# A change to a kernel

A Trainium2 kernel in Tile. Each change is traced through the code before it is run; then its result is given, and at the end why.

## The inputs

From the reference program:

~~~python
D_MODEL = 1024
BATCH = 1
SEQ = 1024
DEPTH = 1
N_META = 16
SSM_WIDTH = D_MODEL // 2
SSM_GROUP = 16
SSM_GROUPS = SSM_WIDTH // SSM_GROUP
SSM_STATE = 64
MLSTM_WIDTH = D_MODEL // 2
MLSTM_HEADS = 4
MLSTM_HEAD_DIM = MLSTM_WIDTH // MLSTM_HEADS
MLSTM_CHUNK = 64
QK_CONV = 4
FFN_DIM = 2816
FFN_CONV = 3
NORM_EPS = 1e-6
PAD_LOG_INPUT_GATE = -1e4
IN_WIDTHS = (SSM_WIDTH, MLSTM_WIDTH, MLSTM_WIDTH, MLSTM_WIDTH, MLSTM_WIDTH, MLSTM_HEADS, MLSTM_HEADS, D_MODEL, D_MODEL)
IN_SPLITS = tuple(int(s) for s in np.cumsum(IN_WIDTHS)[:-1])
N_IN = int(sum(IN_WIDTHS))
HEAD_DIM = 64
D_MIX = D_MODEL
RWKV_WIDTH = D_MIX // 2
ATTN_WIDTH = D_MIX - RWKV_WIDTH
RWKV_HEADS = RWKV_WIDTH // HEAD_DIM
ATTN_HEADS = ATTN_WIDTH // HEAD_DIM
W_LORA = max(32, int(round(1.8 * RWKV_WIDTH ** 0.5 / 32)) * 32)
A_LORA = max(32, int(round(1.8 * RWKV_WIDTH ** 0.5 / 32)) * 32)
G_LORA = max(32, int(round(0.6 * RWKV_WIDTH ** 0.8 / 32)) * 32)
ATTN_COLS = 3 * ATTN_WIDTH
def setup_inputs(seed=0):
    out = dict(first_inputs(seed))
    for name, value in second_inputs(seed + 1).items():
        if name != "x":
            out[name + "_2"] = value
    return out
def setup_inputs(seed=0):
    import zlib
    import numpy as np
    out = dict(_drawn_inputs(seed))
    spreads = {}
    factors = {}
    for name, (base, spread) in spreads.items():
        noise = np.random.default_rng([zlib.crc32(name.encode()), seed]).standard_normal(out[name].shape)
        drawn = base * np.exp(spread * noise) if base else spread * noise
        out[name] = jnp.asarray(drawn.astype(out[name].dtype))
    for name, factor in factors.items():
        out[name] = (out[name] * factor).astype(out[name].dtype)
    return out
~~~

## The kernel

This version passes the check below. Parts that the changes do not touch are left out, as marked.

~~~python
import math
from contextlib import ExitStack, contextmanager
import concourse.bass as bass
import concourse.tile as tile
from concourse import mybir
from concourse._compat import with_exitstack
F32 = mybir.dt.float32
F32R = mybir.dt.float32r
I32 = mybir.dt.int32
AF = mybir.ActivationFunctionType
ALU = mybir.AluOpType
AX = mybir.AxisListType
PSUM = bass.MemoryType.PSUM
DRAM = bass.MemoryType.DRAM
P = 128
D = 1024
KD = 8
NM = 16
T1 = 1040
T2 = 1024
# ... lines 21 to 29 left out
NT = 256
NC = NT // 32
# ... lines 32 to 37 left out
class Build:
    def __init__(self, ctx, tc, I, out, dbg=None):
        self.tc, self.nc, self.I, self.out, self.dbg = tc, tc.nc, I, out, dbg or {}
# ... lines 41 to 43 left out
        self.wp = ctx.enter_context(tc.tile_pool(name="wp", bufs=2))
# ... lines 45 to 62 left out
        self.pp = ctx.enter_context(self.tc.tile_pool(name="ps", bufs=1, space=PSUM))
# ... lines 64 to 67 left out
    def slot(self, shape, dtype=F32, name="s", tag="S"):
        if tag in self.turn:
            self.turn[tag] ^= 1
            tag += "ab"[self.turn[tag]]
        pool, n = self.tags[tag]
        return pool.tile(shape, dtype, tag=tag, name=self.nm(name), bufs=n)
# ... lines 74 to 84 left out
    def small(self, shape, dtype=F32, tag="t", bufs=None):
        return self.sm.tile(shape, dtype, tag=tag, name=self.nm(tag), bufs=bufs)
# ... lines 87 to 93 left out
    def dram(self, shape, name="d"):
        n = self.nm(name)
        return self.dr.tile(shape, F32, tag=n, name=n)
# ... lines 97 to 100 left out
    def dma(self, out, in_):
        self.nc.sync.dma_start(out=out, in_=in_)
    def tt(self, o, a, b, op, eng=None):
        (eng or self.nc.vector).tensor_tensor(out=o, in0=a, in1=b, op=op)
    def ts(self, o, a, s1, op0, s2=None, op1=None, eng=None):
        kw = {} if op1 is None else {"op1": op1}
        (eng or self.nc.vector).tensor_scalar(out=o, in0=a, scalar1=s1, scalar2=s2, op0=op0, **kw)
    def stt(self, o, a, s, b, op0, op1):
        self.nc.vector.scalar_tensor_tensor(out=o, in0=a, scalar=s, in1=b, op0=op0, op1=op1)
    def act(self, o, a, f, **kw):
        self.nc.scalar.activation(o, a, f, **kw)
    def split(self, src, shape, name="hl", hi_eng="act", tag=("XH", "XL")):
# ... lines 113 to 116 left out
    def split_to(self, hi, lo, src, hi_eng="act"):
# ... lines 118 to 125 left out
        raw = self.wp.tile([P, kt, m], F32, tag="wraw", name=self.nm("wraw"))
# ... lines 127 to 130 left out
        hi = self.wp.tile([P, kt, m], F32R, tag="whi", name=self.nm("whi"))
# ... lines 132 to 134 left out
    def wcol(self, src, c0, m, gain=None):
# ... lines 136 to 138 left out
        nc.tensor.matmul(ps, a[0], b[0], start=start, stop=False)
        nc.tensor.matmul(ps, a[0], b[1], start=False, stop=False)
        nc.tensor.matmul(ps, a[1], b[0], start=False, stop=stop)
# ... lines 142 to 151 left out
        self.ident = self.cst([P, P], name="ident")
# ... lines 153 to 190 left out
            st = self.wp.tile([P, P], F32, tag="wraw", name=self.nm("pst"))
# ... lines 192 to 206 left out
        for name, src, n in specs:
# ... lines 208 to 224 left out
    def rstd(self, ps, w, n, out=None):
# ... lines 226 to 239 left out
    def square_acc(self, acc, src, j, a, b, scale=1.0):
        if j == 0:
            self.act(acc[:, a:b], src, AF.Square, scale=scale)
        else:
            sq = self.small([P, 512], tag="sq", bufs=self.nsq)[:, :b - a]
            self.act(sq, src, AF.Square, scale=scale)
            self.tt(acc[:, a:b], acc[:, a:b], sq, ALU.add, eng=self.nc.gpsimd)
    def square_sum(self, ps, src, start, stop, scale=1.0):
        sq = self.small([P, 512], tag="sq", bufs=self.nsq)[:, :src.shape[1]]
        self.act(sq, src, AF.Square, scale=scale)
        self.add_sums(ps, sq, start, stop)
    def rstd_chunk(self, out, acc, a, b, n):
        ps = self.sums_ps()
        self.add_sums(ps, acc[:, a:b], True, True)
        self.rstd(ps, b - a, n, out[:, a:b])
    def load_x(self):
# ... lines 256 to 260 left out
        for i, (a, b) in enumerate(TOK):
            t = self.slot([P, D], name="xn", tag="Y" if i < 8 else "U")
            src = self.I["meta_tokens"] if i == 0 else self.I["x"][0, a - NM:b - NM, :]
            self.dma(out=t[:b - a, :], in_=src)
            nat.append(t)
        for g in range(3):
            toks = TOK[3 * g:3 * g + 3]
            g0, g1 = toks[0][0], toks[-1][1]
            for k in range(KD):
# ... lines 270 to 278 left out
                else:
                    sq = self.small([P, 512], tag="sq", bufs=self.nsq)[:, :g1 - g0]
# ... lines 281 to 318 left out
        self.tt(a, ib, rhi.unsqueeze(2).to_broadcast(sh), ALU.mult, eng=g)
        self.tt(b, ib, rlo.unsqueeze(2).to_broadcast(sh), ALU.mult, eng=g)
        self.tt(t, a, b, ALU.add, eng=g)
# ... lines 322 to 325 left out
        self.tt(a, a, b, ALU.add, eng=g)
        self.ts(a, a, 3.1415925, ALU.min, -3.1415925, ALU.max, eng=g)
        self.act(sin, a, AF.Sin, scale=sgn[:, 0:1])
        self.stt(a, a, -1.0, a, ALU.mult, ALU.max)
        self.act(cos, a, AF.Sin, scale=-1.0, bias=self.hpi[:, 0:1])
    def ssm_params(self):
        nc, I, g = self.nc, self.I, self.nc.gpsimd
        G = 32
# ... lines 334 to 341 left out
        ps = self.q_ps([P, 2, G])
# ... lines 343 to 348 left out
        self.dma(out=dt, in_=I["ssm_log_dt"].to_broadcast([P, G]))
        self.exp_small(dt, dt, [P, G])
        r, la, th, nr, ni, zr, zi, den, t0 = self.pack([G] * 9, "sp", "T")
# ... lines 352 to 356 left out
        ais, ain, _ = (v9(t) for t in pk[1])
# ... lines 358 to 404 left out
        self.tt(self.bb, b1, zrb, ALU.mult, eng=g)
        self.tt(bt, b2, zib, ALU.mult, eng=g)
        self.tt(self.bb, self.bb, bt, ALU.add, eng=g)
        self.tt(self.bb2, b2, zrb, ALU.mult, eng=g)
        self.tt(bt, b1, zib, ALU.mult, eng=g)
        self.tt(self.bb2, self.bb2, bt, ALU.subtract, eng=g)
# ... lines 411 to 416 left out
        cs = self.slot([P, 4, 2, 2, 64], name="cs")
# ... lines 418 to 487 left out
        self.dma(out=du, in_=us)
# ... lines 489 to 507 left out
        self.tt(sw, sw, sin, ALU.mult, eng=g)
        self.tt(z, z, sw, ALU.add, eng=g)
# ... lines 510 to 515 left out
        self.tt(sw, sw, sin, ALU.mult, eng=g)
# ... lines 517 to 527 left out
        self.dma(out=dy, in_=sw)
# ... lines 529 to 545 left out
        self.dma(out=dst[:, 14:], in_=t[:, 14:])
# ... lines 547 to 558 left out
        for _ in range(3):
# ... lines 560 to 562 left out
    def values(self):
# ... lines 564 to 566 left out
        ps = self.q_ps([P, 9, 2])
# ... lines 568 to 577 left out
        for half in range(2):
# ... lines 579 to 586 left out
            for i, (a, b) in enumerate(TOK):
# ... lines 588 to 594 left out
                self.ts(self.v[i][:nt, 2 * half:2 * half + 2, P:], rc[:nt, i, 0:1].unsqueeze(1).to_broadcast([nt, 2, 1]),
# ... lines 596 to 598 left out
    def gate_math(self):
# ... lines 600 to 605 left out
        bg = self.small([P, 8], tag="bg", bufs=1)
        self.dma(out=bg, in_=self.I["b_gates"].to_broadcast([P, 8]))
        bb = lambda i: bg[:, i:i + 4].unsqueeze(1).to_broadcast(sh)
# ... lines 609 to 625 left out
        ps = self.q_ps([P, 2, n])
# ... lines 627 to 632 left out
        nc.tensor.transpose(pt, fl(c), self.ident)
        cm, mr = (self.small([n, P], tag=t, bufs=1) for t in ("cm", "mr"))
        ct = self.small([n, P], tag="ct", bufs=1)
        nc.vector.tensor_copy(ct, pt)
        nc.vector.tensor_tensor_scan(out=cm, data0=ct, data1=ct, initial=NEG, op0=ALU.max, op1=ALU.max)
        pr = self.q_ps([1, n])
        nc.tensor.transpose(pr, cm[:, P - 1:P], self.ident[:n, :n])
        row = self.small([1, 3, 9, 4], tag="row", bufs=1)
        cx, nx, pv = row[:, 0], row[:, 1], row[:, 2]
        nc.vector.tensor_copy(fl(cx), pr)
        self.tt(nx, cx, blast[:1], ALU.add)
        nc.gpsimd.memset(pv[:, 0, :], 0.0)
        t9 = self.small([1, 4, 9], tag="t9", bufs=1)
# ... lines 646 to 656 left out
        mc = self.small([n, 1], tag="mc", bufs=1)
        nc.vector.tensor_copy(mc, pc[:, :1])
        self.ts(mr, cm, mc[:, 0:1], ALU.max)
        dm = self.dram([9, 4, P], "dm")
        self.dma(out=dm.rearrange("n h t -> (n h) t"), in_=mr)
        pn = self.q_ps([P, n])
        nc.tensor.transpose(pn, mr, self.ident[:n, :n])
# ... lines 664 to 667 left out
        self.act(floor, floor, AF.Exp, scale=-1.0)
# ... lines 669 to 673 left out
    def conv_qk(self, j, j0, dst):
        s = 0.5 if j < 4 else 0.5 * 128.0 ** -0.5
        wt = lambda t: self.wqk[:, 8 * t + j:8 * t + j + 1]
        w = self.wcol(self.I["w_in"][0], j0, P, self.par["g_mix_pre"])
# ... lines 678 to 685 left out
        self.act(th, c, AF.Tanh, scale=0.5 / s)
        self.stt(c, th, 1.0, c, ALU.add, ALU.mult)
        self.dma(out=dst, in_=c)
    def mlstm_head(self, h):
        nc, g = self.nc, self.g
        qT, kT = (self.slot([P, T1], name="qk", tag="U") for _ in range(2))
        self.dma(out=qT, in_=self.dq[0, h])
        self.dma(out=kT, in_=self.dq[1, h])
        mb = self.slot([P, T1], name="mb", tag="T")
        self.dma(out=mb[:, :16], in_=g["dm"][0:1, h, 0:16].to_broadcast([P, 16]))
        self.dma(out=mb[:, 16:].rearrange("p (n t) -> p n t", t=P),
                 in_=g["dm"][1:, h, :].unsqueeze(0).to_broadcast([P, 8, P]))
        pT = self.slot([P, T1], name="pT")
        qs = self.slot([P, T1], name="qs")
        for i, (a, b) in enumerate(TOK):
            nt = b - a
            self.stt(pT[:nt, a:b], mb[:nt, a:b], g["c"][:nt, i, h:h + 1], self.mpos[:nt, :nt], ALU.subtract, ALU.max)
            self.act(qs[:, a:b], mb[:, a:b], AF.Exp, scale=-1.0, bias=g["mp"][:, i, h:h + 1])
        self.act(pT[:16, :16], pT[:16, :16], AF.Exp, scale=-1.0)
        self.act(pT[:, 16:], pT[:, 16:], AF.Exp, scale=-1.0)
        self.tt(qs, qs, qT, ALU.mult, eng=nc.gpsimd)
        kn = self.slot([P, 8, P], name="kn")
        for lo, hi in ((0, 1), (1, 5), (5, 9)):
# ... lines 709 to 712 left out
            for i in range(lo, hi):
                a, b = TOK[i]
                nc.tensor.matmul(ps[:nt, i - lo, :], kT[:, a:b], qT[:, a:b], start=True, stop=True)
                if i < 8:
                    nc.tensor.transpose(pk[:nt, i - lo, :], kT[:, a:b], self.ident)
# ... lines 718 to 720 left out
            self.tt(kn[:nt, lo:lo + m, :], pk[:nt, :m],
                    g["ws"][:nt, lo:lo + m, h:h + 1].to_broadcast([nt, m, P]), ALU.mult)
        hv = [self.slot([P, 5, 129], name="hv"), self.slot([P, 4, 129], name="hv")]
        hvi = lambda i: hv[i // 5][:, i % 5]
        ss, r, f, t0 = (self.small([P, 9], tag=t) for t in ("ss", "rr", "ff", "t0"))
# ... lines 726 to 728 left out
        for i, (a, b) in enumerate(TOK):
# ... lines 730 to 734 left out
            nc.scalar.copy(hvi(i)[:nt], ps[:nt])
            sq = self.small([P, 512], tag="sq", bufs=self.nsq)
            self.act(sq[:nt, :P], ps[:nt, :P], AF.Square, accum_out=ss[:nt, i:i + 1])
            if i < 8:
                pc = self.q_ps([P, 129])
                nc.tensor.matmul(pc, kn[:nt, i, :], self.v[i][:nt, h, :], start=True, stop=True)
                Cn = self.small([P, 129], tag="C", bufs=3)
# ... lines 742 to 751 left out
        self.tt(t0, r, r, ALU.mult)
        self.tt(t0, t0, ss, ALU.mult)
        self.ts(ss, t0, 1.0 / 128.0, ALU.mult, EPS, ALU.add)
        self.rsqrt_small(f, ss, t0)
# ... lines 756 to 759 left out
        self.dma(out=to[:, 14:], in_=self.dq[2, h][:, 14:])
        yh, yl = (self.slot([P, T1], F32R, "yb", t) for t in ("XH", "XL"))
        gh = self.par["g_head_norm"][:, h:h + 1]
        for lo, hi in ((0, 3), (3, 6), (6, 9)):
            a0, b0 = TOK[lo][0], TOK[hi - 1][1]
            ps = self.q_ps([P, b0 - a0])
            for i in range(lo, hi):
                a, b = TOK[i]
                nc.tensor.transpose(ps[:, a - a0:b - a0], hvi(i)[:b - a, :P], self.ident[:b - a, :b - a])
# ... lines 769 to 771 left out
            self.act(yh[:, a1:b0], u, AF.Copy, scale=gh)
# ... lines 773 to 775 left out
    def ssm_glu(self, ya):
        yhl = [self.split(t, [P, T1], "yg") for t in ya]
        res = []
        for j in range(4):
            w = self.wcol(self.I["w_ssm_glu"][0], j * P, P)
            t = self.slot([P, T1], name="gl", tag="T")
            self.proj(w, yhl, CHF, lambda ci, a, b, ps: self.act(t[:, a:b], ps, AF.Tanh, scale=0.5))
# ... lines 783 to 786 left out
            res.append((h, l))
        return res
    def merge_a(self, ya):
        res = []
        for j in range(KD):
# ... lines 792 to 795 left out
            res.append(t)
        return res
    def merge_b(self, ma, yb):
        res = []
        for j in range(KD):
# ... lines 801 to 811 left out
            res.append((h, l))
        return res
    def mix_out(self, mg):
        nc = self.nc
        y = [self.slot([P, T1], name="y", tag="Y") for _ in range(KD)]
        acc = self.slot([P, T1], name="acc")
        gq = self.cst([P, KD], name="gq")
        self.ts(gq, self.par["g_mix_post"], 0.25, ALU.mult)
        for j in range(KD - 2):
            def sink(ci, a, b, ps):
                nc.scalar.copy(y[j][:, a:b], ps)
# ... lines 823 to 825 left out
        self.rs = self.slot([P, T1], name="rs", tag="R")
        w = [self.wcol(self.I["w_out"][0], j * P, P) for j in (KD - 2, KD - 1)]
        def products(a, b):
            tot = self.sums_ps()
            self.add_sums(tot, acc[:, a:b], True, False)
            for j in (KD - 2, KD - 1):
                def sink(ci, a, b, ps):
                    nc.scalar.copy(y[j][:, a:b], ps)
# ... lines 834 to 836 left out
        def update(a, b, rp):
            tot = self.sums_ps()
            for j0 in range(0, KD, 3):
# ... lines 840 to 842 left out
                for j in range(j0, j0 + n):
                    if j == len(self.xh):
                        self.xh.append(self.slot([P, T1], F32R, "xh", "XH"))
                        self.xl.append(self.slot([P, T1], F32R, "xl", "XL"))
# ... lines 847 to 853 left out
        for i, (a, b) in enumerate(CHF):
            tot = update(a, b, rp[i])
            if i == 0:
                rp.append(products(*CHF[2]))
# ... lines 858 to 861 left out
    def ffn(self, x, rs, gain, w_gate, w_up, w_down, cw, cb, func, gate_chunks, up_chunks, hist, tg, tw, y=None):
        nc = self.nc
        new = y is None
        if new:
            y = [self.slot([P, T2], name="y", tag="Y") for _ in range(KD)]
        def up(f):
# ... lines 868 to 889 left out
            raw = self.wp.tile([P, KD, P], F32, tag="wraw", name=self.nm("wd"))
            self.dma(out=raw, in_=w_down[cols, :].rearrange("f (k m) -> f k m", m=P))
            wh = self.slot([P, KD, P], F32R, "wdh", tw[0])
            wl = self.slot([P, KD, P], F32R, "wdl", tw[1])
            self.split_to(wh, wl, raw)
            return (h, l), (wh, wl)
        def down(fs, first, chunks, each=None, after=None):
            for a, b in chunks:
                for j in range(KD):
# ... lines 899 to 902 left out
                    if first and new:
                        nc.scalar.copy(y[j][:, a:b], ps)
# ... lines 905 to 911 left out
    def ffn_run(self, up, down, last):
        pend = None
        for f in range(0, NF, 2):
            cur = []
            for i in range(2):
                cur.append(up(f + i))
                if i == 0 and pend:
                    down(pend, f == 2, CH2)
            pend = cur
        last(pend)
    def ffn1(self):
        nc, I, par, x0 = self.nc, self.I, self.par, NM - 2
        xs = [(h[:, x0:], l[:, x0:]) for h, l in self.x]
        sh = lambda ch: [(a - x0, b - x0) for a, b in ch]
        y, up, down = self.ffn(
            xs, self.rs[:, x0:], par["g_ffn_pre"], I["w_ffn_gate"][0], I["w_ffn_up"][0], I["w_ffn_down"][0],
            par["w_ffn_conv"], par["b_ffn_conv"], AF.Gelu_apprx_tanh, sh(CHF), [(2, 514), (514, 1026)], 2, "SSSS", "UT")
        gp = par["g_ffn_post"]
        old = self.xh, self.xl
        self.xh, self.xl = ([t[:, NM:] for t in x] for x in old)
        self.dx2 = self.dram([KD, P, T2], "dx2")
        def last(fs):
            acc = self.slot([P, T2], name="acc")
            self.rs = self.slot([P, T2], name="rs", tag="R")
# ... lines 936 to 947 left out
            for i, (a, b) in enumerate(CH2):
                tot = self.sums_ps()
                for j in range(KD):
# ... lines 951 to 957 left out
                    nc.scalar.copy(h, t)
# ... lines 959 to 962 left out
        self.ffn_run(up, down, last)
# ... lines 964 to 966 left out
    def scales(self):
        par = self.par
        hw = self.cst([P, 16], name="hw")
        self.ts(hw[:, :4], par["w0"], 0.5, ALU.mult)
        self.ts(hw[:, 4:8], par["a0"], 0.5, ALU.mult)
        self.ts(hw[:, 8:12], par["k_a"], 0.5, ALU.mult)
        self.ts(hw[:, 12:], par["k_a"], -0.5, ALU.mult, 1.0, ALU.add)
        self.w0h, self.a0h, self.ka1, self.ka0 = (hw[:, i:i + 4] for i in (0, 4, 8, 12))
        self.mixl = self.cst([32, 1], name="mixl")
        self.dma(out=self.mixl, in_=self.I["rwkv_shift_mix_2"][:, 1664:1696].rearrange("o p -> p o"))
    def constants2(self):
# ... lines 978 to 983 left out
        for r in range(0, P, 32):
            nc.vector.tensor_copy(self.mk[r:r + 32, 1, :], self.triu[:32, :32])
            self.tt(self.mk[r:r + 32, 0, :], self.triu[:32, :32], self.ident[:32, :32], ALU.subtract)
            if r % 64:
                self.ts(self.mk[r:r + 32, 0, :], self.mk[r:r + 32, 0, :], 0.5, ALU.mult)
    def lora_weights(self):
        self.reset = self.small([P, NT], tag="reset", bufs=1)
        self.nc.gpsimd.memset(self.reset, 1.0)
        self.nc.gpsimd.memset(self.reset[:, 0:NT:32], 0.0)
        lw = self.slot([96, 2, 512], F32R, "lw", "L")
        for i, nme in enumerate(("w_lora_up_2", "a_lora_up_2")):
            raw = self.slot([96, 512], name="lr", tag="V")
            for r in range(3):
                self.dma(out=raw[32 * r:32 * r + 32], in_=self.I[nme][0])
            self.nc.scalar.copy(lw[:, i], raw)
            self.tt(lw[64:96, i], raw[64:96], lw[64:96, i].bitcast(F32), ALU.subtract)
        self.lw = lw
    def out_gate(self):
        nc = self.nc
        self.dbon = self.dram([4, P, 2, T2], "dbon")
        raw = self.slot([96, 512], name="lr", tag="V")
        self.dma(out=raw, in_=self.I["g_lora_up_2"][0])
        lg = self.slot([96, 2, 512], F32R, "lg", "Y")
        self.split_to(lg[:, 0], lg[:, 1], raw)
        for a, b in CH2:
            raw = self.slot([96, 512], name="gr", tag="V")
# ... lines 1010 to 1013 left out
            for j in range(4):
                pg = self.q_ps([P, 512])
                cs = slice(j * P, j * P + P)
                self.mm3(pg, (lg[:, 0, cs], lg[:, 1, cs]), (gd[:, 0], gd[:, 1]), True, True)
                t = self.slot([P, 512], name="og", tag="V")
                self.act(t, pg, AF.Copy, scale=0.5)
                self.dma(out=self.dbon[j, :, 1, a:b], in_=t)
    def shifted(self, j0, m, mix):
        w = self.wcol(self.I["w_in_2"][0], j0, m, self.par["mix_norm_gain"])
# ... lines 1023 to 1029 left out
    def lora_in(self):
        self.dlora = self.dram([160, T2], "dlora")
        l1 = self.shifted(1536, P, self.par["mix_lora"][:, 0:1])
        self.act(l1[:32], l1[:32], AF.Tanh)
        self.act(l1[64:], l1[64:], AF.Tanh, scale=0.5)
        self.dma(out=self.dlora[:P], in_=l1)
        l2 = self.shifted(1664, 32, self.mixl[:, 0:1])
        self.act(l2, l2, AF.Tanh, scale=0.5)
        self.dma(out=self.dlora[P:], in_=l2)
    def lora_part(self, part):
        nc = self.nc
        raw = self.slot([64, NT], name="lrw", tag="V")
        self.dma(out=raw, in_=self.dlora[:64, NT * part:NT * part + NT])
        sl = self.small([96, 2, NT], F32R, tag="sl", bufs=1)
        nc.scalar.copy(sl[:32, 0], raw[:32])
        nc.scalar.copy(sl[64:96, 0], raw[:32])
        self.tt(sl[32:64, 0], raw[:32], sl[:32, 0].bitcast(F32), ALU.subtract)
        nc.scalar.copy(sl[32:64, 1], raw[32:])
        nc.scalar.copy(sl[64:96, 1], raw[32:])
        self.tt(sl[:32, 1], raw[32:], sl[32:64, 1].bitcast(F32), ALU.subtract)
        return sl
    def rkv(self, g):
        if g == 0:
            self.drkv = self.dram([3, 4, P, T2], "drkv")
            self.dyn = self.dram([T2, 4, P], "dyn")
            self.dvn = self.dram([T2, 4, P], "dvn")
        for i in range(3):
            for j in (2 * g, 2 * g + 1):
                t = self.shifted(512 * i + j * P, P, self.par["mix"][:, 4 * i + j:4 * i + j + 1])
                self.dma(out=self.drkv[i, j], in_=t)
                self.dump("p", t, lambda o: o[4 * i + j])
                if i < 2:
                    continue
                for h in range(2):
                    ps = self.bank([P, 4, P], "a")
                    for k in range(4):
                        self.nc.tensor.transpose(ps[:, k], t[:, 512 * h + 128 * k:512 * h + 128 * k + 128], self.ident)
# ... lines 1067 to 1097 stand in the diff
        rate = -0.5 * math.exp(-0.5)
        W, WI = ch(tw), ch(cs)
        self.act(tw, cs, AF.Exp, scale=rate)
# ... lines 1101 to 1108 stand in the diff
        self.ts(rn, ps, 1e-24, ALU.max)
        self.act(sq, rn, AF.Ln)
        self.act(sq, sq, AF.Exp, scale=-0.5)
# ... lines 1112 to 1142 stand in the diff
                self.tt(flat(LT[2 * q + e][64:]), ps[r],
                        self.mk[r].rearrange("p i t -> p (i t)").unsqueeze(1).to_broadcast([64, NC, 64]), ALU.mult)
        dm = self.dram([NC, 4, 32, 32], "dm")
        for h in range(4):
            self.dma(out=dm[:, h].rearrange("c s t -> s c t"), in_=LT[h][96:, :, 0, :])
        M = self.slot([P, 32, 32], name="M", tag="U")
        for i in range(4):
            self.dma(out=M[32 * i:32 * i + 32], in_=dm.rearrange("c h s t -> (c h) s t"))
        Z = self.small([P, 8, 32], tag="Z", bufs=1)
        pool.memset(Z, 0.0)
        for i in range(4):
            pool.memset(Z.rearrange("p k t -> p (k t)")[32 * i:32 * i + 32, i:256:36], -0.5)
        for s in range(31):
            k = s // 4 + 1
            n = [P, k, 31 - s]
            t = self.small([P, 256], tag="fs", bufs=1)[:, :k * (31 - s)].rearrange("p (i t) -> p i t", i=k)
            self.tt(t, Z[:, :k, s:s + 1].to_broadcast(n), M[:, s:s + 1, s + 1:].to_broadcast(n), ALU.mult, eng=pool)
            self.tt(Z[:, :k, s + 1:], Z[:, :k, s + 1:], t, ALU.subtract, eng=pool)
        dz = self.dram([NC, 4, 32, 32], "dz")
        for i in range(4):
            self.dma(out=dz.rearrange("c h (k i) t -> i (c h) k t", i=4)[i], in_=Z[32 * i:32 * i + 32])
        XT = self.small([P, NC // 4, 4, 32], tag="XT", bufs=3)
        for a in range(4):
            for k in range(NC // 4):
                self.dma(out=XT[32 * a:32 * a + 32, k], in_=dz[4 * k + a].rearrange("h s t -> s h t"))
        return LT, KH, XT, wd
    def rwkv_state(self, g, c):
        st = self.rstate.setdefault(g, {})
        if c not in st and c < T2 // 32:
            st[c] = self.small([P, 4, 64], tag=f"ST{g}", bufs=3)
            self.dma(out=st[c][64:96], in_=self.dvn[32 * c:32 * c + 32, 2 * g:2 * g + 2, :].rearrange(
                "t q (e v) -> t (q e) v", e=2))
            if c == 0:
                self.nc.gpsimd.memset(st[c][:64], 0.0)
        return st.get(c)
    def rwkv_chain(self, g, part, unit):
        nc, pool = self.nc, self.nc.gpsimd
        LT, KH, XT, wd = unit
        heads = [(h // 2, h % 2, slice(64 * (h % 2), 64 * (h % 2) + 64)) for h in range(4)]
        for c in range(NC):
            cg = NC * part + c
# ... lines 1184 to 1190 stand in the diff
            for d in range(2):
                self.rwkv_state(g, cg + d)
            S = self.rwkv_state(g, cg)
            nxt = self.rwkv_state(g, cg + 1)
            if c % 4 == 0:
                cp = self.bank([P, 2, 4, 64], f"c{g}")
                pn, pa, pu, py = cp[:64, 0], cp[64:96, 0], cp[96:, 0], cp[:, 1]
            for h in range(4):
                nc.tensor.matmul(pu[:, h], LT[h][:96, c, 0, :], S[:96, h], start=True, stop=True, tile_position=(0, 96))
            us = self.small([P, 4, 64], tag="us", bufs=2)
            nc.vector.tensor_copy(us[a:a + 32], pu)
            for h in range(4):
                nc.tensor.matmul(pa[:, h], XT[a:a + 32, k, h], us[a:a + 32, h], start=True, stop=True,
                                 tile_position=(a, 64))
            nc.vector.tensor_copy(S[96:], pa)
            if nxt is not None:
                for h in range(4):
                    nc.tensor.matmul(pn[:, h], kb[:, h], S[:, h], start=True, stop=True, tile_position=(0, 0))
                self.tt(nxt[:64].rearrange("p (q e) v -> p q e v", q=2), pn.rearrange("p (q e) v -> p q e v", q=2),
                        wd[:, :, c].unsqueeze(3).to_broadcast([64, 2, 2, 64]), ALU.mult)
            for h in range(4):
                nc.tensor.matmul(py[a:a + 32, h], LT[h][:, c, 1, :], S[:, h], start=True, stop=True,
                                 tile_position=(0, a))
            if c % 4 == 3:
                t0 = NT * part + 128 * k
                yv = self.small([P, 2, P], tag="yv", bufs=1)
                nc.scalar.copy(yv, py.rearrange("p (q e) v -> p q (e v)", q=2))
                self.dma(out=self.dyn[t0:t0 + P, 2 * g:2 * g + 2, :], in_=yv)
                for q in range(2):
                    for e in range(2):
                        self.dump("ywkv", yv[:, q, 64 * e:64 * e + 64], lambda o: o[t0:t0 + P, 4 * g + 2 * q + e])
            self.rstate[g].pop(cg)
            yield
    def rwkv(self):
# ... lines 1225 to 1243 stand in the diff
        nb = NT // P
        n = 4 * nb
        yn = self.slot([P, nb, 2, P], name="yn", tag="V")
        self.dma(out=yn, in_=self.dyn[t0:t0 + NT, 2 * g:2 * g + 2, :].rearrange("(t p) q v -> p t q v", p=P))
        y = yn.rearrange("p t q (e v) -> p (t q e) v", v=64)
        s, m, r, t = (self.small([P, n], tag=f"gn{i}", bufs=1) for i in range(4))
        nc.vector.tensor_reduce(out=s, in_=y, axis=AX.X, op=ALU.add)
        self.ts(m, s, 1.0 / 64.0, ALU.mult)
        self.tt(y, y, m.unsqueeze(2).to_broadcast([P, n, 64]), ALU.subtract)
        sq = self.slot([P, n, 64], name="sq", tag="V")
        self.act(sq, y, AF.Square)
        nc.vector.tensor_reduce(out=s, in_=sq, axis=AX.X, op=ALU.add)
        self.ts(m, s, 1.0 / 64.0, ALU.mult, 64e-5, ALU.add)
        self.rsqrt_small(r, m, t)
# ... lines 1258 to 1266 stand in the diff
            b = bon[:, 0]
            self.stt(b, ps.rearrange("p i t -> p (i t)"), par["ln_x_w"][:, j:j + 1], b, ALU.mult, ALU.add)
            self.stt(b, b, par["ln_x_b"][:, j:j + 1], bon[:, 1], ALU.add, ALU.mult)
            self.dma(out=self.dy[j][:, t0:t0 + NT], in_=b)
            self.dump("yr", b, lambda o: o[j][:, t0:t0 + NT])
    def attn_in(self):
        self.dqkv = self.dram([3, 4, P, T2], "dqkv")
        for i in range(3):
            for j in range(4):
                w = self.wcol(self.I["w_in_2"][0], 1696 + 512 * i + j * P, P, self.par["mix_norm_gain"])
                t = self.slot([P, T2], name="at", tag="T")
                self.proj(w, self.x, CH2, lambda ci, a, b, ps: self.tt(t[:, a:b], ps, self.rs[:, a:b], ALU.mult))
                self.dma(out=self.dqkv[i, j], in_=t)
            if i < 2:
                self.rotary(i)
    def rotary_tables(self):
        nc, pool = self.nc, self.nc.gpsimd
        ii = self.small([P, 4], I32, tag="ii", bufs=1)
        ff = self.small([P, 5], tag="ff", bufs=1)
# ... lines 1286 to 1293 left out
        fh = self.small([P, 1], F32R, tag="fh", bufs=1)
# ... lines 1295 to 1302 left out
        t = self.small([P, 2, P], tag="rot", bufs=1)
# ... lines 1304 to 1306 left out
    def rotary(self, i):
        rows = self.dqkv[i].rearrange("j (h d) (b t) -> b d (j h) t", h=2, t=P)
        a, b = (self.slot([P, 8, P], name="ro", tag="T") for _ in range(2))
# ... lines 1310 to 1313 left out
        self.tt(a, a, self.cos.to_broadcast([P, 8, P]), ALU.mult)
        self.tt(b, b, self.sin.to_broadcast([P, 8, P]), ALU.mult, eng=self.nc.gpsimd)
# ... lines 1316 to 1344 left out
    def attn_tiles(self):
        pool = self.nc.gpsimd
        self.kl, self.qm = ([self.slot([P, T2], F32R, n, "XHa") for _ in range(2)] for n in ("kl", "qm"))
        self.vx = [self.slot([P, 8, 2, 65], name="vx", tag="XLa") for _ in range(2)]
        for e in range(2):
            self.ts(self.kl[e][64:66], self.ones[64:66, 0:1].to_broadcast([2, T2]), 1.0, ALU.mult, eng=pool)
            pool.memset(self.vx[e][:, :, :, 64:], 1.0)
        self.dmx = self.dram([8, 2, 8, P], "dmx")
    def attn_max(self, j, e, hd):
# ... lines 1354 to 1357 left out
        qq, kk = self.slot([P, T2], F32R, "qq", "whi"), self.slot([P, T2], F32R, "kk", "wlo")
        hd[h] = qq, kk
        for i, t in ((0, qq), (1, kk)):
# ... lines 1361 to 1363 left out
            nc.scalar.copy(t, raw)
            if i == 0:
                nc.scalar.copy(qm[:64], raw[:64])
                self.tt(qq[64:], raw[64:], qq[64:].bitcast(F32), ALU.subtract, eng=pool)
            else:
                self.tt(kl[:64], raw[:64], kk[:64].bitcast(F32), ALU.subtract, eng=pool)
        mx = self.small([P, 9], tag="mx", bufs=2)
        for i in range(8):
            w = (i + 1) * P
            nch = 1 if w <= 512 else 2
            for n in range(nch):
# ... lines 1375 to 1378 left out
                nc.tensor.matmul(ps, qq[:, qs], kk[:, a:bb], start=True, stop=False)
                nc.tensor.matmul(ps, qm[:64, qs], kl[:64, a:bb], start=False, stop=True)
                nc.vector.tensor_tensor_reduce(
                    out=ps[:, :b - a], in0=ps[:, :b - a], in1=self.mask[:, (7 - i) * P + a:(7 - i) * P + b], scale=1.0,
# ... lines 1383 to 1386 left out
        nc.tensor.transpose(pt, mx[:, :8], self.ident)
        mh = self.small([8, 2, P], F32R, tag="mh", bufs=1)
        self.act(mh[:, 0], pt, AF.Copy, scale=-1.0)
        self.stt(mh[:, 1], pt, -1.0, mh[:, 0].bitcast(F32), ALU.mult, ALU.subtract)
        self.dma(out=self.dmx[h].rearrange("r i t -> i r t"), in_=mh.bitcast(F32))
        self.dma(out=qm[64:66].bitcast(F32), in_=self.dmx[h].rearrange("r i t -> r (i t)"))
    def attn_values(self, j):
        vT = self.slot([P, T2], name="vT", tag="wraw")
        self.dma(out=vT, in_=self.dqkv[2, j])
        for h in range(2):
            ps = self.bank([P, 4, P], "a")
            for i in range(4):
                b = 4 * h + i
                self.nc.tensor.transpose(ps[:, i, :], vT[:, b * P:b * P + P], self.ident)
            self.nc.scalar.copy(self.vx[j % 2][:, 4 * h:4 * h + 4, :, :64], ps.rearrange("p i (e v) -> p i e v", e=2))
    def attn_sum(self, j, e, hd):
        nc, pool = self.nc, self.nc.gpsimd
        kl, qm, vx = self.kl[e], self.qm[e], self.vx[j % 2]
        qq, kk = hd.pop(2 * j + e)
        if e == 0:
            self.attn_values(j)
            self.on = self.slot([P, 8, 2, 64], name="on", tag="XLa"), self.small([P, 2, 8, 2], tag="as", bufs=2)
        on, st = self.on
        for ch in range(2):
            po = self.bank([P, 4, 65], "a")
            b = 512 * ch + 512
            last = b // P - 1
            for k in range(last + 1):
                a = max(512 * ch, k * P)
# ... lines 1416 to 1418 left out
                nc.tensor.matmul(ps, kk[:, ks], qq[:, aa:b], start=True, stop=False)
# ... lines 1420 to 1424 left out
                self.act(pT, pT, AF.Exp, scale=0.125)
                for i in range(a // P, b // P):
                    nc.tensor.matmul(po[:, i - 4 * ch], pT[:, i * P - a:i * P - a + P], vx[:, k, e],
                                     start=k == 0 and i == 4 * ch, stop=k == last)
                if k < last:
                    yield
            bs = slice(4 * ch, 4 * ch + 4)
            nc.scalar.copy(on[:, bs, e], po[:, :, :64])
            nc.scalar.copy(st[:, 0, bs, e:e + 1], po[:, :, 64:])
# ... lines 1434 to 1437 left out
        sq = self.slot([P, 8, 2, 64], name="sqa", tag="R")
        self.act(sq, on, AF.Square)
        nc.vector.tensor_reduce(out=ss, in_=sq, axis=AX.X, op=ALU.add)
        f, t = (self.small([P, 8, 2], tag=n, bufs=2) for n in ("af", "at"))
# ... lines 1442 to 1446 left out
        self.tt(on, on, f.unsqueeze(3).to_broadcast([P, 8, 2, 64]), ALU.mult, eng=pool)
        y = self.slot([P, T2], name="yat", tag="R")
        g = self.par["attn_norm_gain"][:, j:j + 1]
        for ch in range(2):
            pb = self.bank([P, 4, P], "a")
            for i in range(4):
                nc.tensor.transpose(pb[:, i], on[:, 4 * ch + i].rearrange("p e v -> p (e v)"), self.ident)
            self.act(y[:, 512 * ch:512 * ch + 512], pb.rearrange("p i t -> p (i t)"), AF.Copy, scale=g)
        self.dump("yattn", y, lambda o: o[j])
        self.dma(out=self.dy[4 + j], in_=y)
    def attn(self):
# ... lines 1458 to 1460 left out
        for i in range(len(heads) + 1):
            cur, nxt = nxt, self.attn_max(*heads[i], hd) if i < len(heads) else None
            if i == 0:
                for _ in nxt:
# ... lines 1465 to 1469 left out
            for _ in cur:
                for _ in range(2 if n % 2 else 1):
# ... lines 1472 to 1474 left out
            if mx:
                for _ in mx:
                    pass
                nxt = self.attn_sum(*heads[i], hd)
    def mix_out2(self):
        nc = self.nc
        ys = []
        for j in range(KD):
            raw = self.slot([P, T2], name="yr", tag="V")
            self.dma(out=raw, in_=self.dy[j])
            ys.append(self.split(raw, [P, T2], "ys"))
        acc = self.slot([P, T2], name="acc", tag="T")
        hs, ls, self.x3 = [], [], []
        for j in range(KD):
# ... lines 1489 to 1491 left out
            h, l = (self.slot([P, T2], F32R, "x3", "V") for _ in range(2))
# ... lines 1493 to 1499 left out
            hs.append(h)
            ls.append(l)
            self.x3.append(xr)
        self.rs = self.slot([P, T2], name="rs", tag="R")
# ... lines 1504 to 1506 left out
    def ffn2(self):
        nc, I, par = self.nc, self.I, self.par
        w = I["w_ffn_up_2"][0]
        y, up, down = self.ffn(
            self.x, self.rs, par["ffn_norm_gain"], w[:, :FF], w[:, FF:], I["w_ffn_down_2"][0],
            par["ffn_conv_w"], par["ffn_conv_b"], AF.Silu, CH2, CH2, 0, ("XH", "XL", "XH", "XL"), ("XH", "XL"), self.x3)
        g = self.slot([P, D], name="g", tag="T")
        self.dma(out=g, in_=I["final_norm_gain_2"].unsqueeze(0).to_broadcast([P, D]))
        def after(a, b):
            for i in range(a // P, b // P):
                o = self.slot([P, D], name="o", tag="V")
                ss, m, r, t = (self.small([P, 2], tag=f"fn{i}", bufs=2) for i in range(4))
                pss = []
                for h in range(2):
                    ps = self.q_ps([P, 4, P])
                    for k in range(4):
                        nc.tensor.transpose(ps[:, k, :], y[4 * h + k][:, i * P:i * P + P], self.ident)
                    pss.append(ps.rearrange("p k d -> p (k d)"))
# ... lines 1525 to 1551 left out
def block2(B):
    B.rstate = {}
    B.dy = B.dram([KD, P, T2], "dy2")
    with B.region("b2m", Y=8, K=2, L=3, V=8, U=1):
# ... lines 1556 to 1560 left out
        B.rkv(0)
# ... lines 1562 to 1567 left out
        for part in range(T2 // NT):
            for g in range(2):
                B.rwkv_out(g, part)
    B.nsq = 1
    B.use = {}
    with B.region("b2f", Y=8, V=16):
        B.mix_out2()
        B.ffn2()
def emit(tc, I, out, dbg=None, upto=99):
    with ExitStack() as ctx:
# ... lines 1578 to 1580 left out
        B.par = B.params([
# ... lines 1582 to 1595 left out
            ("k_k", I["k_k_2"][0].rearrange("(k p) -> k p", p=P), 4),
            ("k_a", I["k_a_2"][0].rearrange("(k p) -> k p", p=P), 4),
            ("r_k", I["r_k_2"][0].rearrange("(k h) p -> k (h p)", h=2), 4),
# ... lines 1599 to 1630 left out
~~~

## The check

Each version is built for the chip and then run in the instruction-level simulator with its race detector on. The run must end, and the outputs must be finite and agree with the reference within bounds. A version can fail by a data race, a semaphore race, a deadlock, NaN or inf, wrong values, a read of memory that it has not written, or a refusal by the build. The simulator fills memory that was never written with NaN and refuses most reads of bytes that still belong to an earlier tile. Tile gives a tile its slot at its first write; tiles of one tag take their slots in the order in which the code first writes them, while other ready work may be reordered; a deadlock over slots is found when the kernel is built.

## Change 1, to the kernel above

~~~diff
--- before.py
+++ after.py
@@ -1067,31 +1067,34 @@
                     vn = t[:, 512 * h:512 * h + 512].rearrange("p (k v) -> p k v", v=P)
                     self.nc.scalar.copy(vn, ps)
                     self.dma(out=self.dvn[512 * h:512 * h + 512, j].rearrange("(k t) v -> t k v", t=P), in_=vn)
-    def rwkv_unit(self, g, part, sl):
+    def rwkv_prep(self, u):
         nc, v, pool, par = self.nc, self.nc.vector, self.nc.gpsimd, self.par
-        u = 2 * part + g
+        part, g = u // 2, u % 2
+        sl = self.lora_part(part)
         t0 = NT * part
         ch = lambda t: t.rearrange("p q (c t) -> p q c t", t=32)
-        V, tw, cs, sq, rn = (self.slot([P, 2, NT], name="pr", tag="V") for _ in range(5))
+        tw, cs, sq, rn = (self.slot([P, 2, NT], name="pr", tag="V") for _ in range(4))
         WK = [self.slot([P, NC, 2, 32], name="WK", tag="V") for _ in range(2)]
-        KH = self.slot([P, 2, NC, 2, 32], name="KH", tag="K" if u < 2 else "XHb")
-        wd = self.small([64, 2, NC, 2], tag="wd", bufs=4)
-        K, ta = KH[:, :, :, 0], KH[:, :, :, 1]
-        pairs = [(q, WK[q][:, :, 0], WK[q][:, :, 1], lambda n, j=2 * g + q: (par[n] if isinstance(n, str) else n)[:, j:j + 1])
-                 for q in range(2)]
+        if u < 2:
+            KH = self.slot([P, 2, NC, 2, 32], name="KH", tag="K")
+            KH = [KH[:, q] for q in range(2)]
+        else:
+            KH = [self.slot([P, NC, 2, 32], name="KH", tag="V") for _ in range(2)]
+        wd = self.small([64, 2, NC, 2], tag="wd", bufs=6)
+        pairs = [(q, WK[q][:, :, 0], WK[q][:, :, 1], KH[q][:, :, 0], KH[q][:, :, 1],
+                  lambda n, j=2 * g + q: (par[n] if isinstance(n, str) else n)[:, j:j + 1]) for q in range(2)]
         src = self.drkv[:, 2 * g:2 * g + 2, :, t0:t0 + NT]
-        for q, kk, R, col in pairs:
-            self.dma(out=K[:, q], in_=src[1, q].rearrange("p (c t) -> p c t", t=32))
-        for q, kk, R, col in pairs:
+        for q, kk, R, K, ta, col in pairs:
+            self.dma(out=K, in_=src[1, q].rearrange("p (c t) -> p c t", t=32))
+        for q, kk, R, K, ta, col in pairs:
             self.dma(out=R, in_=src[0, q].rearrange("p (c t) -> p c t", t=32))
-        self.dma(out=V, in_=src[2].rearrange("q p t -> p q t"))
-        for q, kk, R, col in pairs:
+        for q, kk, R, K, ta, col in pairs:
             ps = self.q_ps([P, 2, NT])
             j = 2 * g + q
             for i in range(2):
                 nc.tensor.matmul(ps[:, i], self.lw[:, i, j * P:j * P + P], sl[:, i], start=True, stop=True)
             self.act(tw[:, q], ps[:, 0], AF.Tanh, scale=0.5, bias=col(self.w0h))
-            self.act(ta[:, q], ps[:, 1].rearrange("p (c t) -> p c t", t=32), AF.Tanh, scale=0.5, bias=col(self.a0h))
+            self.act(ta, ps[:, 1].rearrange("p (c t) -> p c t", t=32), AF.Tanh, scale=0.5, bias=col(self.a0h))
         self.ts(tw, tw, 1.0, ALU.add)
         for q in range(2):
             v.tensor_tensor_scan(out=cs[:, q], data0=self.reset, data1=tw[:, q], initial=0.0, op0=ALU.mult, op1=ALU.add)
@@ -1101,8 +1104,8 @@
         self.act(cs, cs, AF.Exp, scale=-rate)
         for e in range(2):
             v.tensor_copy(wd[:, :, :, e], W[64 * e:64 * e + 64, :, :, 31])
-        for q, kk, R, col in pairs:
-            self.ts(kk, K[:, q], col("k_k"), ALU.mult)
+        for q, kk, R, K, ta, col in pairs:
+            self.ts(kk, K, col("k_k"), ALU.mult)
             self.act(ch(sq)[:, q], kk, AF.Square)
         ps = self.q_ps([P, 2, NT])
         nc.tensor.matmul(ps, self.blk, sq, start=True, stop=True)
@@ -1112,31 +1115,47 @@
         self.stt(rn, rn, -0.5, sq, ALU.mult, ALU.mult)
         self.tt(rn, rn, sq, ALU.mult, eng=pool)
         self.stt(rn, rn, 1.5, sq, ALU.add, ALU.mult)
-        for q, kk, R, col in pairs:
-            self.tt(kk, kk, ch(rn)[:, q], ALU.mult)
         x = ch(rn)
-        for q, kk, R, col in pairs:
-            self.ts(x[:, q], ta[:, q], col(self.ka1), ALU.mult, col(self.ka0), ALU.add)
-            self.stt(ta[:, q], ta[:, q], 1.0, kk, ALU.add, ALU.mult)
-        self.tt(K, K, x, ALU.mult)
-        for q, kk, R, col in pairs:
-            self.stt(x[:, q], R, col("r_k"), K[:, q], ALU.mult, ALU.mult)
+        for q, kk, R, K, ta, col in pairs:
+            self.tt(kk, kk, x[:, q], ALU.mult)
+            self.ts(x[:, q], ta, col(self.ka1), ALU.mult, col(self.ka0), ALU.add)
+            self.stt(ta, ta, 1.0, kk, ALU.add, ALU.mult)
+            self.tt(K, K, x[:, q], ALU.mult)
+            self.stt(x[:, q], R, col("r_k"), K, ALU.mult, ALU.mult)
         ps = self.q_ps([P, 2, NT])
         nc.tensor.matmul(ps, self.blk, rn, start=True, stop=True)
-        self.tt(sq, ps, V, ALU.mult)
+        nc.scalar.copy(sq, ps)
         self.dma(out=self.dbon[2 * g:2 * g + 2, :, 0, t0:t0 + NT].rearrange("q p t -> p q t"), in_=sq)
+        for q, kk, R, K, ta, col in pairs:
+            self.tt(KH[q], KH[q], WI[:, q].unsqueeze(2).to_broadcast([P, NC, 2, 32]), ALU.mult)
+            self.tt(kk[:, :, 1:], kk[:, :, 1:], W[:, q, :, :31], ALU.mult)
+            self.tt(R, R, W[:, q], ALU.mult)
+        if u < 2:
+            return KH, WK, wd
+        dk = self.dram([2, 2, P, NC, 2, 32], "dk")
+        for q in range(2):
+            self.dma(out=dk[0, q], in_=KH[q])
+            self.dma(out=dk[1, q], in_=WK[q])
+        return dk, None, wd
+    def rwkv_unit(self, u, prep):
+        nc, pool = self.nc, self.nc.gpsimd
+        KH, WK, wd = prep
+        if u > 1:
+            dk, KH = KH, self.slot([P, 2, NC, 2, 32], name="KH", tag="XHb")
+            self.dma(out=KH, in_=dk[0].rearrange("q p c i t -> p q c i t"))
+            KH = [KH[:, q] for q in range(2)]
+            WK = [self.slot([P, NC, 2, 32], name="WK", tag="V") for _ in range(2)]
+            for q in range(2):
+                self.dma(out=WK[q], in_=dk[1, q])
         LT = [self.slot([P, NC, 2, 32], name="LT", tag="XLb" if u % 3 == 2 else "Y") for _ in range(4)]
         flat = lambda t: t.rearrange("p c i t -> p c (i t)")
-        for q, kk, R, col in pairs:
-            self.tt(KH[:, q], KH[:, q], WI[:, q].unsqueeze(2).to_broadcast([P, NC, 2, 32]), ALU.mult)
-            self.tt(kk[:, :, 1:], kk[:, :, 1:], W[:, q, :, :31], ALU.mult)
-            self.tt(R, R, W[:, q], ALU.mult)
+        for q in range(2):
             ps = self.q_ps([P, NC, 64])
             for e in range(2):
                 r = slice(64 * e, 64 * e + 64)
                 nc.scalar.copy(LT[2 * q + e][:64], WK[q][r])
                 for c in range(NC):
-                    nc.tensor.matmul(ps[r, c, :], KH[r, q, c].rearrange("p i t -> p (i t)"),
+                    nc.tensor.matmul(ps[r, c, :], KH[q][r, c].rearrange("p i t -> p (i t)"),
                                      WK[q][r, c].rearrange("p i t -> p (i t)"), start=True, stop=True)
             for e in range(2):
                 r = slice(64 * e, 64 * e + 64)
@@ -1184,7 +1203,7 @@
             a, k = 32 * (c % 4), c // 4
             pw = self.bank([P, 2, 64], "w")
             for q, e, r in heads:
-                nc.tensor.matmul(pw[r, q], KH[r, q, c].rearrange("p i t -> p (i t)"), self.ident[r, r], start=True, stop=True)
+                nc.tensor.matmul(pw[r, q], KH[q][r, c].rearrange("p i t -> p (i t)"), self.ident[r, r], start=True, stop=True)
             kb = self.kb[(2 * c + g) % 4]
             for e in range(2):
                 nc.scalar.copy(kb[64:, e::2], pw[64 * e:64 * e + 64])
@@ -1225,19 +1244,24 @@
         self.kb = [self.small([P, 4, 64], tag="kb", bufs=4) for _ in range(4)]
         for t in self.kb:
             self.nc.gpsimd.tensor_copy(t[:64], self.ident[:64, :64].unsqueeze(1).to_broadcast([64, 4, 64]))
-        last = None
-        for u in range(2 * (T2 // NT) + 1):
+        n = 2 * (T2 // NT)
+        prep, last = [], None
+        def ahead(k):
+            while len(prep) < min(k, n):
+                prep.append(self.rwkv_prep(len(prep)))
+        for u in range(n + 1):
             cur = None
-            if u < 2 * (T2 // NT):
-                part, g = u // 2, u % 2
-                if u == 1:
-                    self.rkv(1)
-                cur = self.rwkv_chain(g, part, self.rwkv_unit(g, part, self.lora_part(part)))
+            if u < n:
+                ahead(u + 1)
+                cur = self.rwkv_chain(u % 2, u // 2, self.rwkv_unit(u, prep[u]))
             for _ in range(NC // 2):
                 for chain in (last, cur):
                     if chain:
                         next(chain)
             last = cur
+            if u == 0:
+                self.rkv(1)
+            ahead(2 * u + 3)
     def rwkv_out(self, g, part):
         nc, par, pool = self.nc, self.par, self.nc.gpsimd
         t0 = NT * part
@@ -1258,9 +1282,11 @@
         self.tt(y, y, r.unsqueeze(2).to_broadcast([P, n, 64]), ALU.mult, eng=pool)
         for q in range(2):
             j = 2 * g + q
-            bon = self.slot([P, 2, NT], name="bon", tag="V")
-            nc.vector.tensor_copy(bon[:, 0, :1], yn[:, 0, q, :1])
-            self.dma(out=bon, in_=self.dbon[j, :, :, t0:t0 + NT])
+            bon = self.slot([P, 3, NT], name="bon", tag="K")
+            nc.vector.tensor_copy(bon[:, :, :1], yn[:, 0, q, :3].unsqueeze(2))
+            self.dma(out=bon[:, :2], in_=self.dbon[j, :, :, t0:t0 + NT])
+            self.dma(out=bon[:, 2], in_=self.drkv[2, j, :, t0:t0 + NT])
+            self.tt(bon[:, 0], bon[:, 0], bon[:, 2], ALU.mult, eng=pool)
             ps = self.q_ps([P, nb, P])
             for i in range(nb):
                 nc.tensor.transpose(ps[:, i, :], yn[:, i, q], self.ident)
~~~

### Trace

1. The diff in order.
 - `rwkv_unit` is split. `rwkv_prep(u)` calls `lora_part` itself, drops the V tile, allocates tw, cs, sq, rn (tag V) and WK×2 (V), takes KH from K for u<2 and as two V tiles for u≥2, and raises wd to `bufs=6`.
 - The per-q loops now use K and ta views `KH[q][:, :, 0]` and `KH[q][:, :, 1]`.
 - The V multiply becomes `nc.scalar.copy(sq, ps)`. The decay multiplies move into prep, and for u≥2 KH and WK spill to DRAM `dk`.
 - `rwkv_unit(u, prep)` reloads KH (XHb) and WK (V) for u>1, then fills LT with q_ps products.
 - The chain indexes `KH[q][r, c]`.
 - `rwkv` runs preps ahead by `ahead(2 * u + 3)`, and `rkv(1)` moves to the end of trip 0.
 - `rwkv_out`: bon becomes [P,3,NT] in tag K and multiplies by v.

2. Shapes of the split. WK is [P,8,2,32], so `WK[q][:, :, 0]` is [P,8,32], and `ch(tw)[:, q]` is [P,8,32]. `KH[q]` is [P,8,2,32] on both paths, and `WI[:, q].unsqueeze(2)` broadcasts to it. `KH[q][r, c].rearrange("p i t -> p (i t)")` is [64,64], as before. The views agree.

3. Is the reordered arithmetic the same? The old code scaled kk by rn for both q and then reused `x = ch(rn)`. The new loop does, per q, `kk*x[:, q]`, then overwrites `x[:, q]`, then forms ta, K and x. Each q touches only its own half of rn, so q=1 still finds its reciprocal norm. The values stand.

4. The bonus. Prep stores the blk product unmultiplied; `rwkv_out` reads it with gate row 1 into `bon[:, :2]`, reads `self.drkv[2, j, :, t0:t0 + NT]` into `bon[:, 2]`, and multiplies on GpSimd. All three are SBUF operands, so GpSimd's bar from PSUM is not met. `yn[:, 0, q, :3].unsqueeze(2)` is [P,3,1] and matches `bon[:, :, :1]`. bon is 768 floats against KH's 1024 in K. This closes. `nc.scalar.copy(sq, ps)` moves PSUM to SBUF on ScalarE, which may read PSUM.

5. Does `rkv(1)` precede the first g=1 read? Trip 0 runs `ahead(1)`, i.e. prep 0 (g=0), and `rkv(0)` is called in `block2`. After trip 0's chain steps come `rkv(1)` and `ahead(3)`, so prep 1 reads `drkv` rows 2 and 3 after they are written. It closes by that order.

6. wd life. After trip 0, preps 0..2 exist; after trip 1, 0..4; after trip 2, 0..6; after trip 3, all 8. Each trip advances each chain by NC//2=4 steps, so chain u ends in trip u+1. After trip 2 chains 0 and 1 are done, so wd 2..6 are live: 5 of 6. After trip 3, 3..7: 5. It fits.

7. V slots, trip 0. The region line gives `V=8`. Prep 0 uses raw, KH in K, WK×2, tw, cs, sq, rn: at most 7. Unit 0 follows directly and reads WK. The old unit used raw + five + WK×2 = 8, which fits the constant.

8. V slots, end of trip 0: `ahead(3)` writes prep 1 and then prep 2, before `rwkv_unit(1, prep[1])` appears in the code. Prep 1 returns `KH, WK, wd` (u<2, no spill), so its two WK tiles stay in V until unit 1 reads them: `nc.scalar.copy(LT[2 * q + e][:64], WK[q][r])` and the matmul with `WK[q][r, c]`. Prep 1's own tw, cs, sq and rn can be freed when prep 1 ends.

9. Prep 2 (u=2) by first write: raw (freed by the copies into sl); K DMAs write KH×2; R DMAs write WK×2; then tw (Tanh), cs (scan), sq (Square), rn. At cs the count is 2 (prep 1 WK) + 2 + 2 + 1 + 1 = 8. sq is the ninth.

10. Can something of prep 2 be freed before sq? tw is W and cs is WI, both read at the end (`self.tt(R, R, W[:, q], ALU.mult)`, the `WI` multiply). KH and WK are read by the spill at the end. None ends before sq. So sq waits for prep 1's WK, hence for unit 1.

11. Can unit 1 be pulled ahead of the blocked prep 2? Its LT tiles are tag Y: unit 0 holds 4, unit 1 takes 4, of 8, so the copies can run. Its matmuls need `ps = self.q_ps([P, NC, 64])`. Prep 2 takes q_ps four times: two lora products, one on sq, one on rn. The sq product cannot be written until sq has a slot, and unit 1's q_ps tiles come later in the code. If q_ps draws on one tag, first writes go in code order, so unit 1's matmuls wait behind prep 2's sq product. sq waits for WK, WK waits for unit 1's matmuls: a cycle. The body of `q_ps` is left out; two alternating tags would still put unit 1's two tiles behind prep 2's third and fourth.

12. Later trips. Trip 1's end preps 3 and 4 at 8 V slots each, with nothing of unit 1 held and each spilled to `dk`; unit 2's WK reload then takes two. Those trips fit, so the overfull place is only prep 2 beside prep 1. Spill and reload of `dk` use matching layouts `[2, 2, P, NC, 2, 32]`.

13. Weighing. The arithmetic, order of `rkv(1)`, wd and bon all hold. The V tag needs 10 live tiles in 8 slots, and the release it waits for lies behind a PSUM tile that depends on the missing slot. That does not depend on timing and would be found when the kernel is built. The doubt left is the unseen `q_ps` ring. The forecast is a deadlock over slots.

Verdict before the run: it deadlocks (chance of passing: 14 in 100).

### Result

The version deadlocked.

~~~text
DeadlockException: Deadlock detected!
Tile Z_2159_15644 (needed by I-15645, InstMemset from kernel.py::1171) is waiting for a slot of tag 'Z' of pool 'b2ms' (bufs=1); all of that tag's slots are held by Z_2053_15074.
Tile ST1_2106_15344 (needed by I-15345, InstDMACopy from kernel.py::102) is waiting for a slot of tag 'ST1' of pool 'b2ms' (bufs=3); all of that tag's slots are held by ST1_2092_15224, ST1_2093_15227, ST1_2100_15286.
Tile pr_2033_14953 (needed by I-14982, InstActivation from kernel.py::111) is waiting for a slot of tag 'V' of pool 'b2m' (bufs=8); all of that tag's slots are held by KH_2037_14957, KH_2038_14958, WK_2021_14885, WK_2022_14886, WK_2035_14955, WK_2036_14956, pr_2031_14951, pr_2032_14952.
Tile ST0_2109_15373 (needed by I-15374, InstDMACopy from kernel.py::102) is waiting for a slot of tag 'ST0' of pool 'b2ms' (bufs=3); all of that tag's slots are held by ST0_2088_15194, ST0_2097_15257, ST0_2103_15315.
Tile pw_2108_15366 (needed by I-15367, InstMatmult from kernel.py::1206) is waiting for a slot of tag 'x2' of pool 'ps' (bufs=1); all of that tag's slots are held by pw_2105_15337.
Tile whi_3203_21400 (needed by I-21402, InstTensorCopy from kernel.py::119) is waiting for a slot of tag 'whi' of pool 'wp' (bufs=2); all of that tag's slots are held by whi_3185_21260, whi_3193_21328.
Tile wraw_3222_21542 (needed by I-21543, InstDMACopy from kernel.py::102) is waiting for a slot of tag 'wraw' of pool 'wp' (bufs=2); all of that tag's slots are held by wraw_3202_21398, wraw_3212_21470.
If the tiles on a line above must be live at the same time, raise bufs= for their tag or give some of them another tag.
  line 1653, in kernel: with _tile.TileContext(nc, schedule_with_timeline_sim=True) as tc:
~~~

## Trying a fix

Steps 8 to 11 found this. `pr_2033` is prep 2's sq. `WK_2021` and `WK_2022` are prep 1's; the other six holders are prep 2's. Unit 1 must precede prep 2 in the code, so only the first look-ahead needs shortening; that costs no extra space or DRAM copy.

~~~diff
--- before.py
+++ after.py
@@ -1262,5 +1262,5 @@
             if u == 0:
                 self.rkv(1)
-            ahead(2 * u + 3)
+            ahead(2 * u + 3 if u else 2)
     def rwkv_out(self, g, part):
         nc, par, pool = self.nc, self.par, self.nc.gpsimd
~~~

Trip 0 now ends with prep 1, at most 2 + 6 V tiles even beside unit 0's WK. Unit 1 then reads its WK before preps 2, 3 and 4 are written, each needing 8 V slots and spilling before the next. The wd counts stay at 5 of 6 live. Left-out parts, such as the XHb count and the space total, and the so far unrun spill, reload and bonus paths could still hide a fault; most of that reads as sound. Chance of passing: 77 in 100.

The patched version passed the check.

The run confirms that unit 1's place before prep 2 breaks the cycle; the patched version was not run on a chip. The patch cures the fault and gives up only prep 2's place in trip 0; later trips keep their look-ahead. "Unit 1 must precede prep 2 in the code" is too strong: spilling prep 1's WK to DRAM, as preps from 2 on do, would also free those V slots.

## Why change 1 failed

The rule comes from the code and the message: tiles kept for a consumer that comes later in the code count against the tag together with the next producer's peak, unless that consumer can run first. Before the change, `rwkv_unit` made and read WK in one call, so no later unit's preparation came between. That unit 1 was held back through `q_ps` stays likely, since its body is left out and the message names no tile of it.

On a chip. The build stops while the instructions are being ordered, so no program exists and nothing reaches a chip.

The trace in hindsight. The forecast was right. Steps 8 to 10 decided it, and the message's eight holders match the count in step 9. Step 11 rested on the left-out body of `q_ps`; the message shows that prep 1's WK was never released but does not name that PSUM link, so the reason stays likely. The passing run bears out the spill and reload, `wd` at 6, the moved `rkv(1)` and the three-row `bon` together, since the patched version keeps all of them. The trace named no second fault.

To carry over. When a producer is run ahead of its consumer in emission order, count the slots of each shared tag held by results not yet consumed plus the new producer's peak, for the first trips separately where they skip the spill. Then check whether the consumer that frees them must first write a tile, of the same tag or another, queued behind one of the blocked producer.
